# Two-block network: retention, gated convolution and feed-forward with adaptive modulation

A Trainium2 kernel in Tile, and a series of changes to it. Each change is traced through the code, then its result is given.

The kernel runs a retention block over 1024 tokens with 256 context tokens, a feed-forward block, a gated convolution block and a second feed-forward block. Each float32 operand of the large products is split into a high and a low float32r half, `mm3` accumulates three matmuls per product in PSUM, and many of the large products follow seven-product block schemes (`strassen`, `by_tokens`). Small pieces of side work, such as norms, operand building, `ada_next` batches and `finish`, wait in the deque `hooks`, and `unit_done` pops them between products. Tiles come from `up` (38 units), `tp` (13), `ep` (6, replaced by 12 in `lp` after `close`) and eight PSUM banks, and intermediate results go through DRAM tiles. Tile draws every semaphore from the data dependencies and hands out slots at first write, in code order per tag.

## The inputs

The reference program's inputs, by name, type and shape:

~~~text
x: float32 [1, 1024, 1024]
c: float32 [1, 1024]
ctx: float32 [1, 256, 1024]
c_ctx: float32 [1024]
ada_w: float32 [2, 1024, 6144]
ada_b: float32 [2, 6144]
norm_mix: float32 [2, 1024]
norm_ffn: float32 [2, 1024]
ret_w_qkvg: float32 [1, 1024, 6144]
ret_w_o: float32 [1, 2048, 1024]
conv_w_in: float32 [1, 1024, 3072]
conv_w: float32 [1, 3, 1024]
conv_w_out: float32 [1, 1024, 1024]
ffn_w1: float32 [2, 1024, 2816]
ffn_w3: float32 [2, 1024, 2816]
ffn_w2: float32 [2, 2816, 1024]
final_norm: float32 [1024]
~~~

## The kernel

This version passes the check below.

~~~python
from collections import deque
from contextlib import ExitStack
import numpy as np
import concourse.bass as bass
import concourse.tile as tile
from concourse import mybir
from concourse._compat import with_exitstack
from concourse.masks import make_identity
F32 = mybir.dt.float32
F32R = mybir.dt.float32r
I32 = mybir.dt.int32
AF = mybir.ActivationFunctionType
ALU = mybir.AluOpType
P = 128
D = 1024
T = 1024
CTX = 256
TB = 512
NTB = T // TB
KT = D // P
HEADS = 4
DK = 256
DV = 512
NCH = T // P
NCX = CTX // P
FH = 2816
FT = FH // P
EPS = 1e-6
R_O = ((0, 6), (6, 6), (12, 4))
R_F = ((0, 6), (6, 6), (12, 6), (18, 4))
R_C = ((0, 4), (4, 4))
C_ADAB = 0
C_NMIX = 96
C_NFFN = 112
C_FIN = 128
C_CONV = 136
N_COLS = 160
N_UNITS = 38
N_EXTRA = 6
N_TILES = 13
@with_exitstack
def hybrid_kernel(ctx: ExitStack, tc: tile.TileContext, a: dict):
    nc = tc.nc
    const = ctx.enter_context(tc.tile_pool(name="const", bufs=1))
    up = ctx.enter_context(tc.tile_pool(name="up", bufs=N_UNITS))
    tp = ctx.enter_context(tc.tile_pool(name="tp", bufs=N_TILES))
    sm = ctx.enter_context(tc.tile_pool(name="sm", bufs=4))
    dr = ctx.enter_context(tc.tile_pool(name="dr", bufs=1, space=bass.MemoryType.DRAM))
    pp = ctx.enter_context(
        tc.tile_pool(name="pp", bufs=8, space=bass.MemoryType.PSUM, reuse_waits="tile")
    )
    def unit():
        return up.tile([P, 2, 512], F32R, tag="u", name="u")
    def raw():
        return up.tile([P, 1024], F32, tag="u", name="raw")
    def ttile():
        return tp.tile([P, 512], F32, tag="t", name="tt")
    first_phase = ExitStack()
    extra = {"e": first_phase.enter_context(tc.tile_pool(name="ep", bufs=N_EXTRA))}
    def raw2():
        return extra["e"].tile([P, 1024], F32, tag="e", name="raw2")
    def next_phase():
        first_phase.close()
        extra["l"] = ctx.enter_context(tc.tile_pool(name="lp", bufs=2 * N_EXTRA))
    def ttile2():
        return extra["l"].tile([P, 512], F32, tag="l", name="t2")
    def bank():
        return pp.tile([P, 512], F32, tag="p", name="ps")
    cols = const.tile([P, N_COLS], F32, name="cols")
    nc.sync.dma_start(cols, a["cols"])
    cc = const.tile([P, KT, 2], F32, name="cc")
    nc.sync.dma_start(cc, a["cc"])
    sc = const.tile([P, KT, 2], F32, name="sc")
    nc.scalar.activation(sc, cc, AF.Silu)
    ident = const.tile([P, P], F32, name="ident")
    make_identity(nc, ident)
    ones = const.tile([P, P], F32, name="ones")
    nc.vector.memset(ones, 1.0)
    hooks = deque()
    def unit_done(n=1):
        for _ in range(n):
            if hooks:
                hooks.popleft()()
    def flush():
        while hooks:
            hooks.popleft()()
    def nothing():
        pass
    def split(dst_hi, dst_lo, src, eng=None):
        nc.scalar.copy(dst_hi, src)
        (eng or nc.vector).tensor_sub(dst_lo, src, dst_hi.bitcast(F32))
    def mm3(ps, w_hi, w_lo, x_hi, x_lo, first, last, group=True):
        kw = {} if group else {"skip_group_check": True}
        nc.tensor.matmul(ps, w_hi, x_lo, start=first, stop=False, **kw)
        nc.tensor.matmul(ps, w_lo, x_hi, start=False, stop=False, **kw)
        nc.tensor.matmul(ps, w_hi, x_hi, start=False, stop=last, **kw)
    def rsqrt(dst, v, n):
        s = sm.tile([P, 8], I32, tag="rs_i", name="rs_i")
        nc.vector.tensor_scalar(
            s[:, :n], v.bitcast(I32), 1, None, op0=ALU.logical_shift_right
        )
        nc.vector.tensor_scalar(
            dst.bitcast(I32), s[:, :n], -1, 1597463007, op0=ALU.mult, op1=ALU.add
        )
        for _ in range(3):
            u = sm.tile([P, 8], F32, tag="rs_u", name="rs_u")
            nc.vector.tensor_tensor(u[:, :n], dst, dst, op=ALU.mult)
            nc.vector.scalar_tensor_tensor(
                u[:, :n], u[:, :n], -0.5, v, op0=ALU.mult, op1=ALU.mult
            )
            nc.vector.scalar_tensor_tensor(
                dst, u[:, :n], 1.5, dst, op0=ALU.add, op1=ALU.mult
            )
    def to_scale(s, gain):
        nc.vector.scalar_tensor_tensor(s, s, 1.0, gain, op0=ALU.add, op1=ALU.mult)
    def ada_raw(i, b):
        out = []
        for half in range(2):
            r = raw()
            nc.sync.dma_start(r, a["ada_w"][i, b, :, half * 1024 : (half + 1) * 1024])
            out += [r[:, k * 256 : (k + 1) * 256] for k in range(4)]
        return out
    mods = {
        (i, n): const.tile([P, KT], F32, name=f"ada_{i}_{n}")
        for i, n in ((0, 2), (0, 4), (0, 3), (0, 5), (1, 1), (1, 0), (1, 2), (1, 4), (1, 3), (1, 5))
    }
    gains = {(0, 4): C_NFFN, (1, 1): C_NMIX + 8, (1, 4): C_NFFN + 8}
    todo = deque((i, n, b) for i, n in mods for b in range(4))
    def ada_next():
        if not todo:
            return
        i, n, b = todo.popleft()
        r = ada_raw(i, n * 4 + b)
        box = []
        def rows(k0, k1):
            if k0 == 0:
                box.append(ttile()[:, :256])
                nc.vector.tensor_scalar(box[0], r[0], sc[:, 0, 0:1], None, op0=ALU.mult)
            for kt in range(max(k0, 1), k1):
                nc.vector.scalar_tensor_tensor(
                    box[0], r[kt], sc[:, kt, 0:1], box[0], op0=ALU.mult, op1=ALU.add
                )
        def over_partitions():
            ps = bank()
            for j in range(2):
                nc.tensor.matmul(
                    ps[:, j : j + 1], box[0][:, j * P : (j + 1) * P], ones[:, 0:1],
                    start=True, stop=True,
                )
            o = C_ADAB + i * 48 + n * 8 + b * 2
            out = mods[i, n][:, b * 2 : b * 2 + 2]
            nc.vector.tensor_tensor(out, ps[:, :2], cols[:, o : o + 2], op=ALU.add)
            if (i, n) in gains:
                to_scale(out, cols[:, gains[i, n] + b * 2 : gains[i, n] + b * 2 + 2])
        hooks.extend([nothing] + [lambda k=k: rows(k, k + 2) for k in range(0, KT, 2)])
        hooks.extend([nothing, over_partitions])
    def urgent(work):
        hooks.extendleft(reversed(work))
    def ada_both(i, chunk, mid=nothing):
        cps = bank()
        for half in range(2):
            ps = bank()
            for e in range(2):
                r = ada_raw(i, chunk * 4 + half * 2 + e)
                for kt in range(KT):
                    nc.tensor.matmul(
                        ps[:2, e * 256 : (e + 1) * 256], sc[:, kt], r[kt],
                        start=kt == 0, stop=kt == KT - 1,
                    )
            row = ttile()
            nc.scalar.copy(row[:2], ps[:2])
            if half == 0:
                mid()
            for n in range(4):
                c = half * 4 + n
                nc.tensor.transpose(
                    cps[:, 2 * c : 2 * c + 2], row[:2, n * P : (n + 1) * P], ident[:2, :2]
                )
        out = const.tile([P, KT, 2], F32, name=f"adab_{i}_{chunk}")
        o = C_ADAB + i * 48 + chunk * 8
        nc.vector.tensor_tensor(
            out, cps[:, : 2 * KT].rearrange("p (k v) -> p k v", v=2),
            cols[:, o : o + 8].unsqueeze(2).to_broadcast([P, KT, 2]), op=ALU.add,
        )
        return out
    def sq_add(acc, h, first, n=512, eng=nc.vector):
        if first:
            nc.scalar.activation(acc[:, :n], h, AF.Square)
        else:
            s = ttile()
            nc.scalar.activation(s[:, :n], h, AF.Square)
            eng.tensor_tensor(acc[:, :n], acc[:, :n], s[:, :n], op=ALU.add)
    def rstd_diag(acc, n):
        nb = n // P
        ps = bank()
        for j in range(nb):
            nc.tensor.matmul(
                ps[:, j : j + 1], acc[:, j * P : (j + 1) * P], ones[:, 0:1],
                start=True, stop=True,
            )
        v = sm.tile([P, 8], F32, tag="rs_v", name="rs_v")
        nc.vector.tensor_scalar(
            v[:, :nb], ps[:, :nb], 1.0 / D, EPS, op0=ALU.mult, op1=ALU.add
        )
        y = sm.tile([P, 8], F32, tag="rs_y", name="rs_y")
        rsqrt(y[:, :nb], v[:, :nb], nb)
        dg = ttile()
        for j in range(nb):
            nc.vector.tensor_scalar(
                dg[:, j * P : (j + 1) * P], ident, y[:, j : j + 1], None, op0=ALU.mult
            )
        return dg
    def spread(dg, n):
        rb = bank()
        nc.tensor.matmul(rb[:, :n], ones, dg[:, :n], start=True, stop=True)
        return rb
    def modulated(dst_hi, dst_lo, h, s, sh, rb, n, eng=None):
        nc.vector.scalar_tensor_tensor(
            h, h, s, rb[:, :n], op0=ALU.mult, op1=ALU.mult
        )
        if eng is None:
            nc.scalar.activation(dst_hi, h, AF.Identity, bias=sh)
            nc.vector.scalar_tensor_tensor(
                dst_lo, h, sh, dst_hi.bitcast(F32), op0=ALU.add, op1=ALU.subtract
            )
        else:
            nc.scalar.activation(h, h, AF.Identity, bias=sh)
            split(dst_hi, dst_lo, h, eng)
    def load_raw(src, nk, alloc=raw):
        out = []
        for j in range(2):
            r = alloc()
            nc.sync.dma_start(r[:, : nk * P], src[:, j * nk * P : (j + 1) * nk * P])
            out.append(r)
        return out
    def load_pair(src, nk, other=()):
        raws = load_raw(src, nk)
        out = {}
        u, used = None, 4
        for j in range(2):
            kt = 0
            while kt < nk:
                if used == 4:
                    u, used = unit(), 0
                n = min(4 - used, nk - kt)
                s = slice(used * P, (used + n) * P)
                split(
                    u[:, 0, s], u[:, 1, s], raws[j][:, kt * P : (kt + n) * P],
                    nc.gpsimd if len(out) // 4 in other else nc.vector,
                )
                for k in range(n):
                    c = slice((used + k) * P, (used + k + 1) * P)
                    out[kt + k, j] = (u[:, 0, c], u[:, 1, c])
                used += n
                kt += n
        return out
    def product(xs, w, nk, tb, j):
        ps = bank()
        for kt in range(nk):
            x = xs[kt, tb]
            mm3(ps, *w[kt, j], x[:, 0], x[:, 1], kt == 0, kt == nk - 1)
        return ps
    def linear(xs, nk, blocks, tokens_first=False, between=None, pops=1):
        def one(w, tb, consume):
            for j in range(2):
                consume(j, tb, product(xs, w, nk, tb, j), False)
                unit_done(pops)
        ws = {}
        def weights(n):
            if n < len(blocks) and n not in ws:
                src = blocks[n][0]
                ws[n] = src if isinstance(src, dict) else load_pair(src, nk)
        weights(0)
        if tokens_first:
            for tb in range(NTB):
                for n, (_, consume, *_) in enumerate(blocks):
                    weights(n + 1)
                    one(ws[n], tb, consume)
                if between is not None:
                    between(tb)
        else:
            for n, (_, consume, *_) in enumerate(blocks):
                weights(n + 1)
                for tb in range(NTB):
                    one(ws[n], tb, consume)
    def from_dram(xs, src, k0, n, tbs=range(NTB)):
        for tb in tbs:
            for k in range(n):
                if (k, tb) not in xs:
                    t = ttile()
                    nc.sync.dma_start(t, src(k0 + k, tb))
                    x = unit()
                    split(x[:, 0], x[:, 1], t)
                    xs[k, tb] = x
    S_X = {4: "21-11", 5: "22", 2: "11", 3: "12-22", 1: "11+22", 6: "11+12", 7: "21+22"}
    S_W = {4: "22", 5: "11+12", 2: "21+22", 3: "11", 1: "11+22", 6: "21-11", 7: "12-22"}
    S_ORDER = (4, 5, 2, 3, 1, 6, 7)
    S_AHEAD = 4
    def combined(parts, name, eng):
        if len(name) == 2:
            return parts[name]
        t = ttile()
        op = ALU.add if name[2] == "+" else ALU.subtract
        eng.tensor_tensor(t, parts[name[:2]], parts[name[3:]], op=op)
        return t
    def s_operand(xs, b, n, kt):
        name = S_X[n]
        parts = {f"{i + 1}{j + 1}": (kt + 4 * i, j) for i in range(2) for j in range(2)}
        if name in parts and parts[name] in xs:
            return xs[parts[name]]
        t = combined(
            {k: b[v] for k, v in parts.items()}, name, nc.gpsimd if kt % 2 else nc.vector
        )
        u = unit()
        split(u[:, 0], u[:, 1], t)
        return u
    def strassen(xc, blocks, tail, alloc=raw):
        seq = [(p, n) for p in range(len(blocks)) for n in S_ORDER]
        raws, ws = {}, {}
        def load(p):
            if p < len(blocks) and p not in raws:
                r = load_raw(blocks[p][0], KT, alloc)
                raws[p] = {
                    f"{j + 1}{i + 1}": r[j][:, i * 512 : (i + 1) * 512]
                    for i in range(2) for j in range(2)
                }
        def weight(i):
            if i < len(seq):
                p, n = seq[i]
                t = combined(raws[p], S_W[n], nc.vector)
                u = unit()
                split(u[:, 0], u[:, 1], t)
                ws[i] = u
        ahead = [lambda: load(0)] + [lambda i=i: weight(i) for i in range(S_AHEAD)]
        return ahead, lambda: strassen_products(xc, blocks, tail, seq, ws, load, weight)
    def strassen_products(xc, blocks, tail, seq, ws, load, weight):
        banks, m = {}, {}
        for i, (p, n) in enumerate(seq):
            consume = blocks[p][1]
            if n == S_ORDER[0]:
                load(p + 1)
                blocks[p][2]()
            if i == len(seq) - tail[0]:
                tail[1]()
            while i not in ws:
                hooks.popleft()()
            weight(i + S_AHEAD)
            first = {4: "v", 5: "z", 1: "x", 6: "y"}.get(n)
            where = first or {2: "v", 3: "z", 7: "x"}[n]
            if first:
                banks[where] = bank()
            ps, w = banks[where], ws.pop(i)
            for kt in range(4):
                c = slice(kt * P, (kt + 1) * P)
                x = xc[n][kt]
                mm3(
                    ps, w[:, 0, c], w[:, 1, c], x[:, 0], x[:, 1],
                    first is not None and kt == 0, kt == 3, False,
                )
            if n in (4, 5, 1):
                m[n] = ttile()
                nc.scalar.copy(m[n], ps)
            if n == 2:
                consume(1, 0, ps, False)
            if n == 3:
                consume(0, 1, ps, False)
                nc.vector.tensor_sub(m[4], m[4], m[5])
                nc.vector.tensor_add(m[5], m[4], ps)
                nc.vector.tensor_sub(m[5], m[5], banks["v"])
            if n == 1:
                nc.vector.tensor_add(m[5], m[5], m[1])
            if n == 6:
                nc.vector.tensor_add(m[5], m[5], ps)
                consume(1, 1, m[5], True)
            if n == 7:
                nc.vector.tensor_add(m[4], m[4], ps)
                consume(0, 0, m[4], True)
            unit_done()
    def spilled(name, *counts, shape=(P, 512)):
        if not counts:
            return dr.tile(list(shape), F32, name=name)
        return [spilled(f"{name}_{i}", *counts[1:], shape=shape) for i in range(counts[0])]
    q_d = spilled("q_d", HEADS, 2, NTB)
    k_d = spilled("k_d", HEADS, (NCH + NCX) // 2)
    v_d = spilled("v_d", HEADS, NCH + NCX)
    g_d = spilled("g_d", HEADS, NCH)
    s_d = spilled("s_d", HEADS, NTB)
    og_d = spilled("og_d", HEADS, NTB, shape=(P, 4, 512))
    u_d = spilled("u_d", FT, NTB)
    h_d = spilled("h_d", KT, NTB)
    def piece(src):
        out = []
        for e in range(2):
            r = raw2()
            nc.sync.dma_start(r, src[:, e * 1024 : (e + 1) * 1024])
            out += [r[:, :512], r[:, 512:]]
        return out
    def in_parts(src):
        u = unit()
        split(u[:, 0], u[:, 1], src)
        return u
    ct = [ttile() for _ in range(KT // 2)]
    for t, src in zip(ct, a["cxT"]):
        nc.scalar.dma_start(t, src)
    ch = [ct[kt // 2][:, (kt % 2) * CTX : (kt % 2 + 1) * CTX] for kt in range(KT)]
    acc = ttile()
    for kt, h in enumerate(ch):
        sq_add(acc, h, kt == 0, CTX)
    box = {}
    s1 = ada_both(0, 1, lambda: box.update(dg=rstd_diag(acc, CTX)))
    to_scale(s1, cols[:, C_NMIX : C_NMIX + 8].unsqueeze(2).to_broadcast([P, KT, 2]))
    ctx_blocks = [a["w_kc"][0, j] for j in range(2)]
    ctx_blocks += [a["w_v"][h // 2, h % 2] for h in range(HEADS)]
    c_raws, c_ws = {}, {}
    def ctx_load(n):
        if n < 2 * len(ctx_blocks):
            c_raws[n] = piece(ctx_blocks[n // 2][n % 2])
    def ctx_weight(b, kt):
        if b < len(ctx_blocks):
            c_ws[b, kt] = in_parts(c_raws[2 * b + kt // 4][kt % 4])
    def middle():
        rb = spread(box["dg"], CTX)
        for kt, h in enumerate(ch):
            nc.vector.scalar_tensor_tensor(
                h, h, s1[:, kt, 1:2], rb[:, :CTX], op0=ALU.mult, op1=ALU.mult
            )
        ctx_load(0)
        ctx_load(1)
        for kt in range(4):
            ctx_weight(0, kt)
    sh1 = ada_both(0, 0, middle)
    ac = {}
    for kt, h in enumerate(ch):
        if kt % 2 == 0:
            x = unit()
        ac[kt] = x[:, :, (kt % 2) * CTX : (kt % 2 + 1) * CTX]
        sh = sh1[:, kt, 1:2]
        nc.scalar.activation(ac[kt][:, 0], h, AF.Identity, bias=sh)
        nc.vector.scalar_tensor_tensor(
            ac[kt][:, 1], h, sh, ac[kt][:, 0].bitcast(F32), op0=ALU.add, op1=ALU.subtract
        )
    xr = [raw() for _ in range(KT)]
    xt = {(kt, tb): xr[kt][:, tb * TB : (tb + 1) * TB] for kt in range(KT) for tb in range(NTB)}
    xc = {n: {} for n in S_ORDER}
    def load_x(tb):
        for kt in range(KT):
            nc.sync.dma_start(xt[kt, tb], a["xT"][kt, tb])
    def x_hooks(tb):
        box = {}
        def sq(k2):
            if k2 == 0:
                box["acc"] = ttile()
            for kt in (2 * k2, 2 * k2 + 1):
                sq_add(box["acc"], xt[kt, tb], kt == 0, TB, nc.gpsimd)
        def diag():
            box["dg"] = rstd_diag(box["acc"], TB)
        def mod(k2):
            if k2 == 0:
                box["rb"] = spread(box["dg"], TB)
            for kt in (2 * k2, 2 * k2 + 1):
                h = xt[kt, tb]
                nc.vector.scalar_tensor_tensor(
                    h, h, s1[:, kt, 0:1], box["rb"], op0=ALU.mult, op1=ALU.mult
                )
                nc.scalar.activation(h, h, AF.Identity, bias=sh1[:, kt, 0:1])
        return (
            [lambda k2=k2: sq(k2) for k2 in range(4)],
            [nothing, diag, nothing] + [lambda k2=k2: mod(k2) for k2 in range(4)],
        )
    def x_operand(n, kt):
        xc[n][kt] = s_operand({}, xt, n, kt)
    def operand_hooks(n):
        return [lambda kt=kt: x_operand(n, kt) for kt in range(4)]
    kdec = const.tile([P, HEADS, NCH + NCX, 2], F32, name="kdec")
    nc.scalar.dma_start(kdec, a["kdec"])
    odec = const.tile([P, HEADS, 2], F32, name="odec")
    nc.scalar.dma_start(odec, a["odec"])
    lg = [
        [float(np.float32(np.log1p(-np.exp2(-e - h)))) for e in (5.0, 5.5)]
        for h in range(HEADS)
    ]
    steps = NCX + NCH
    vs, qh, kh, sh, st, s_hl, part, loaded, gates = {}, {}, {}, {}, {}, {}, {}, {}, {}
    ss = [sm.tile([P, NCH], F32, name=f"ss{h}", bufs=1) for h in range(HEADS)]
    ys = [sm.tile([P, NCH], F32, name=f"ys{h}", bufs=1) for h in range(HEADS)]
    def chunk(n, d):
        return NCH + n if n < NCX else (n - NCX if d == 0 else NCH + NCX - 1 - n)
    def get(key, src):
        if key not in loaded:
            t = ttile()
            nc.sync.dma_start(t, src)
            loaded[key] = t
    def load_update(h, n, d):
        c = chunk(n, d)
        get(("k", h, c // 2, d), k_d[h][c // 2])
        get(("v", h, c), v_d[h][c])
    def load_read(h, n, d):
        c = chunk(n, d)
        for m in range(2):
            get(("q", h, c // 4, m), q_d[h][m][c // 4])
        if d == 0:
            get(("s", h, c // 4), s_d[h][c // 4])
            get(("v", h, c), v_d[h][c])
    def value(h, c):
        if (h, c) not in vs:
            v = loaded["v", h, c]
            t = unit()
            nc.scalar.copy(t[:, 0], v)
            nc.gpsimd.tensor_sub(t[:, 1], v, t[:, 0].bitcast(F32))
            vs[h, c] = t
    def prepare_update(h, n, d):
        c = chunk(n, d)
        k = loaded["k", h, c // 2, d][:, (c % 2) * DK : (c % 2 + 1) * DK]
        kd = kdec[:, h, c, d : d + 1]
        t = tp.tile([P, 2, DK], F32R, tag="t", name="kh")
        nc.scalar.activation(t[:, 0], k, AF.Copy, scale=kd)
        nc.vector.scalar_tensor_tensor(
            t[:, 1], k, kd, t[:, 0].bitcast(F32), op0=ALU.mult, op1=ALU.subtract
        )
        kh[h, n, d] = t
        value(h, c)
    def prepare_read(h, n, d):
        if d == 0:
            value(h, chunk(n, d))
    def prepare_queries(h, n, d):
        c = chunk(n, d)
        if (h, c // 4) not in qh:
            qh[h, c // 4] = []
            for m in range(2):
                t = unit()
                split(t[:, 0], t[:, 1], loaded["q", h, c // 4, m])
                qh[h, c // 4].append(t)
        if d == 0 and (h, c // 4) not in sh:
            t = unit()
            split(t[:, 0], t[:, 1], loaded["s", h, c // 4])
            sh[h, c // 4] = t
    def update(h, n, d):
        c = chunk(n, d)
        if n == 0:
            st[d] = [bank(), bank()]
        v, k = vs[h, c], kh[h, n, d]
        for m in range(2):
            mm3(
                st[d][m], k[:, 0, m * P : (m + 1) * P], k[:, 1, m * P : (m + 1) * P],
                v[:, 0], v[:, 1], n == 0, True, n == 0,
            )
        if n >= NCX - 1:
            f = float(np.exp((n - NCX + 1) * P * lg[h][d]))
            s_hl[d] = []
            for m in range(2):
                s = unit()
                nc.scalar.activation(s[:, 0], st[d][m], AF.Copy, scale=f)
                nc.vector.scalar_tensor_tensor(
                    s[:, 1], st[d][m], f, s[:, 0].bitcast(F32),
                    op0=ALU.mult, op1=ALU.subtract,
                )
                s_hl[d].append(s)
    def read(h, n, d):
        c = chunk(n, d)
        q = qh[h, c // 4]
        t0 = slice((c % 4) * P, (c % 4 + 1) * P)
        ops = bank()
        for m in range(2):
            mm3(
                ops, q[m][:, 0, t0], q[m][:, 1, t0],
                s_hl[d][m][:, 0], s_hl[d][m][:, 1], m == 0, m == 1 and d == 1,
            )
        if d == 0:
            v, s = vs[h, c], sh[h, c // 4]
            mm3(ops, s[:, 0, t0], s[:, 1, t0], v[:, 0], v[:, 1], False, True)
        od = odec[:, h, d : d + 1]
        if (h, c) not in part:
            ob = ttile2()
            nc.scalar.activation(ob, ops, AF.Copy, scale=od)
            part[h, c] = ob
            return
        o = part[h, c]
        nc.vector.scalar_tensor_tensor(o, ops, od, o, op0=ALU.mult, op1=ALU.add)
        sq = ttile()
        nc.scalar.activation(sq, o, AF.Square, accum_out=ss[h][:, c : c + 1])
    def rms(h):
        vv = sm.tile([P, 8], F32, tag="rs_v", name="rs_v")
        nc.vector.tensor_scalar(vv, ss[h], 1.0 / DV, EPS, op0=ALU.mult, op1=ALU.add)
        rsqrt(ys[h], vv, NCH)
    def gate(h, c):
        if c < NCH:
            gt = ttile()
            nc.sync.dma_start(gt, g_d[h][c])
            gates[h, c] = gt
    def finish(h, c):
        gt = gates[h, c]
        nc.vector.scalar_tensor_tensor(
            gt, part[h, c], ys[h][:, c : c + 1], gt, op0=ALU.mult, op1=ALU.mult
        )
        ot = bank()
        for b in range(4):
            nc.tensor.transpose(ot[:, b * P : (b + 1) * P], gt[:, b * P : (b + 1) * P], ident)
        og = ttile()
        nc.scalar.copy(og, ot)
        t0 = (c % 4) * P
        nc.scalar.dma_start(
            og_d[h][c // 4][:, :, t0 : t0 + P], og.rearrange("p (b t) -> p b t", b=4)
        )
        gate(h, c + 2)
    def og_of(k, tb):
        return og_d[k // 4][tb][:, k % 4]
    seq = [(None, (0, 0))]
    for h in range(HEADS):
        for n in range(1, steps):
            nxt = (h, n) if n < steps - 1 else ((h + 1, 0) if h + 1 < HEADS else None)
            seq.append(((h, n) if n >= NCX else None, nxt))
    def ahead(i, on_read, on_update, d):
        if i < len(seq):
            if seq[i][0] is not None:
                on_read(*seq[i][0], d)
            if seq[i][1] is not None:
                on_update(*seq[i][1], d)
    def start():
        for i in range(3):
            for d in range(2):
                ahead(i, load_read, load_update, d)
        for d in range(2):
            ahead(0, prepare_read, prepare_update, d)
    def no_update(h, n, d):
        pass
    def ctx_out(b, t, ps):
        out = ttile()
        nc.scalar.copy(out, ps)
        if b >= 2:
            nc.scalar.dma_start(v_d[b - 2][NCH + t], out)
            return
        for e in range(2):
            nc.scalar.dma_start(
                k_d[2 * b + e][NCH // 2][:, t * DK : (t + 1) * DK], out[:, e * DK : (e + 1) * DK]
            )
    def ctx_layer(tail):
        load_x(0)
        ctx_load(2)
        load_x(1)
        for kt in range(4, KT):
            ctx_weight(0, kt)
        for b in range(len(ctx_blocks)):
            ps = [bank() for _ in range(NCX)]
            if b == len(ctx_blocks) - 1:
                urgent(tail)
            for kt in range(KT):
                if kt % 4 == 0:
                    ctx_load(2 * b + 3 + kt // 4)
                ctx_weight(b + 1, kt)
                w = c_ws.pop((b, kt))
                for t in range(NCX):
                    x = ac[kt][:, :, t * P : (t + 1) * P]
                    mm3(ps[t], x[:, 0], x[:, 1], w[:, 0], w[:, 1], kt == 0, kt == KT - 1)
                if kt % 2 == 1:
                    unit_done(2 if b > 1 and kt % 4 == 1 else 1)
            for t in range(NCX):
                ctx_out(b, t, ps[t])
    T_ORDER = (4, 2, 6, 3, 5, 1, 7)
    T_PIECE = {4: "22", 2: "21", 6: "11", 5: "12"}
    def by_tokens(blocks):
        seq = [(p, n) for p in range(len(blocks)) for n in T_ORDER]
        raws, ws = {}, {}
        def load(i):
            if i < len(seq) and seq[i][1] in T_PIECE:
                p, n = seq[i]
                name = T_PIECE[n]
                raws[p, name] = piece(blocks[p][0][int(name[0]) - 1, int(name[1]) - 1])
        def weight(i, kt):
            if i < len(seq):
                p, n = seq[i]
                parts = {k: r[kt] for (b, k), r in raws.items() if b == p}
                ws[i, kt] = in_parts(combined(parts, S_W[n], nc.vector))
        def loads():
            load(0)
            load(1)
        ahead = [loads] + [lambda kt=kt: weight(0, kt) for kt in range(4)]
        return ahead, lambda at={}: by_tokens_products(blocks, seq, ws, load, weight, at)
    def by_tokens_products(blocks, seq, ws, load, weight, at):
        banks, pa, pb = {}, {}, {}
        for i, (p, n) in enumerate(seq):
            if i in at:
                at[i]()
            load(i + 2)
            while len(xc[n]) < 4 or len(ws) < 4:
                hooks.popleft()()
            consume = blocks[p][1]
            w = [ws.pop((i, kt)) for kt in range(4)]
            for t in range(4):
                weight(i + 1, t)
                own = n in (4, 6, 3, 1)
                if own:
                    banks[t] = bank()
                ps = banks[t]
                for kt in range(4):
                    x = xc[n][kt][:, :, t * P : (t + 1) * P]
                    mm3(
                        ps, x[:, 0], x[:, 1], w[kt][:, 0], w[kt][:, 1],
                        own and kt == 0, kt == 3, False,
                    )
                if n == 4:
                    pa[t] = ttile()
                    nc.scalar.copy(pa[t], ps)
                if n == 2:
                    consume(1, t, ps, False)
                    pb[t] = ttile()
                    nc.vector.tensor_sub(pb[t], pa[t], ps)
                if n in (6, 3, 1):
                    nc.vector.tensor_add(pb[t], pb[t], ps)
                if n in (3, 7):
                    nc.vector.tensor_add(pa[t], pa[t], ps)
                if n == 5:
                    consume(0, 4 + t, ps, False)
                    nc.vector.tensor_sub(pa[t], pa[t], ps)
                if n == 1:
                    consume(1, 4 + t, pb[t], True)
                if n == 7:
                    consume(0, t, pa[t], True)
                unit_done()
            blocks[p][2](n)
    def turned(h, c0, k2):
        ps = bank()
        for e in range(2):
            for m in range(2):
                o = e * DK + m * P
                nc.tensor.transpose(ps[:, o : o + P], k2[m][:, e * P : (e + 1) * P], ident)
        t = ttile()
        nc.scalar.copy(t, ps)
        nc.scalar.dma_start(k_d[h][c0 // 2], t)
    def scores(h, tb, qs, ks):
        ps = bank()
        for c in range(4):
            o = c * P
            for m in range(2):
                nc.tensor.matmul(
                    ps[:, o : o + P], ks[m][:, o : o + P], qs[m][:, o : o + P],
                    start=m == 0, stop=m == 1,
                )
        t = ttile()
        nc.vector.tensor_tensor(
            t.rearrange("p (c i) -> p c i", c=4), ps.rearrange("p (c i) -> p c i", c=4),
            mask[:, h].unsqueeze(1).to_broadcast([P, 4, P]), op=ALU.mult,
        )
        nc.scalar.dma_start(s_d[h][tb], t)
    rope = {}
    def load_rope():
        rope["t"] = [raw(), raw()]
        for e in range(2):
            nc.scalar.dma_start(rope["t"][e], a["rope"][:, e])
        mask_t = ttile()
        nc.scalar.dma_start(mask_t, a["mask"])
        rope["mask"] = mask_t.rearrange("p (h i) -> p h i", h=HEADS)
    def rotary(alloc, done):
        early = {}
        def consume(j, tb, ps, own):
            cos, sin = (r[:, tb * TB : (tb + 1) * TB] for r in rope["t"])
            if not own:
                early[tb] = ttile(), ttile()
                for t, f in zip(early[tb], (cos, sin)):
                    nc.vector.tensor_tensor(t, ps, f, op=ALU.mult)
                return
            c, s = early.pop(tb)
            t = ttile()
            nc.gpsimd.tensor_tensor(t, ps, sin if j else cos, op=ALU.mult)
            nc.gpsimd.tensor_tensor(ps, ps, cos if j else sin, op=ALU.mult)
            def sums():
                r = alloc()
                out = [r[:, :TB], r[:, TB:]]
                if j:
                    nc.vector.tensor_sub(out[0], c, t)
                    nc.vector.tensor_add(out[1], s, ps)
                else:
                    nc.vector.tensor_sub(out[0], t, s)
                    nc.vector.tensor_add(out[1], ps, c)
                done(tb, out)
            urgent([nothing, sums])
        return consume
    def head_blocks(h):
        qs = {}
        def queries(tb, out):
            qs[tb] = out
            for m in range(2):
                nc.scalar.dma_start(q_d[h][m][tb], out[m])
        def keys(tb, ks):
            def both():
                for e in range(2):
                    turned(h, tb * 4 + e * 2, [k[:, e * 2 * P : (e + 1) * 2 * P] for k in ks])
            hooks.extend([lambda: scores(h, tb, qs[tb], ks), both])
        return [
            (a["w_q"][h], rotary(raw2, queries), nothing),
            (a["w_k"][h], rotary(raw, keys), nothing),
        ]
    def valued(p):
        def consume(j, c, ps, own):
            t = ps
            if not own:
                t = ttile()
                nc.scalar.copy(t, ps)
            nc.scalar.dma_start(v_d[2 * p + j][c], t)
        return consume
    def gated(p):
        def consume(j, c, ps, own):
            t = ps if own else ttile()
            nc.scalar.activation(t, ps, AF.Silu)
            nc.scalar.dma_start(g_d[2 * p + j][c], t)
        return consume
    def between(n):
        if n in (4, 6, 5, 7):
            ada_next()
    (sq0, mod0), (sq1, mod1) = x_hooks(0), x_hooks(1)
    hooks.extend(sq0 + mod0)
    for f, g in zip(sq1, operand_hooks(4)):
        hooks.extend([f, g])
    hooks.extend(operand_hooks(2) + mod1)
    for n in T_ORDER[2:]:
        hooks.extend(operand_hooks(n))
    v_ahead, v_products = by_tokens(
        [(a["w_v"][p], valued(p), between if p else lambda n: None) for p in range(2)]
    )
    qk_ahead, qk_products = strassen(
        xc, [x for h in range(HEADS) for x in head_blocks(h)], (S_AHEAD, lambda: urgent(g_ahead)), raw2
    )
    g_ahead, g_products = by_tokens([(a["w_g"][p], gated(p), between) for p in range(2)])
    last = 2 * len(T_ORDER) - 1
    def close():
        next_phase()
        start()
    ctx_layer(v_ahead)
    v_products({last - 1: load_rope, last: lambda: urgent(qk_ahead)})
    mask = rope["mask"]
    qk_products()
    rope.clear()
    g_products({last: close})
    xs_first = {}
    for i, (r, _) in enumerate(seq):
        for d in range(2):
            ahead(i, read, update, d)
            ahead(i + 1, prepare_read, prepare_update, d)
            ahead(i + 2, prepare_queries, no_update, d)
            ahead(i + 3, load_read, load_update, d)
            unit_done()
            if i == len(seq) - 3 + d:
                from_dram(xs_first, og_of, 0, 3 + 3 * d, (0,))
        if r is not None and r[1] == steps - 1:
            h = r[0]
            rms(h)
            for c in range(2):
                gate(h, c)
            hooks.append(nothing)
            hooks.extend(lambda h=h, c=c: finish(h, c) for c in range(NCH))
    n_first = R_O[0][1]
    w_first = load_pair(a["w_o"][:, : n_first * 256], n_first)
    from_dram(xs_first, og_of, 0, n_first)
    first = {}
    for n in range(4):
        first[n // 2, n % 2] = product(xs_first, w_first, n_first, n // 2, n % 2)
        unit_done(3 if n == 0 else 2)
    flush()
    H = {}
    def out_proj(src, ranges, w, gate, consume, residual, keep=True, pre=None, early=None):
        accs = [ttile() for _ in range(NTB)]
        o = 0
        for r, (k0, n) in enumerate(ranges):
            final = r == len(ranges) - 1
            blocks = []
            for pr in range(4):
                def add(j, tb, ps, _, pr=pr, r=r, final=final):
                    kt = pr * 2 + j
                    if j == 0 and tb == 0 and not final:
                        ada_next()
                    if r == 0:
                        H[kt, tb] = ttile2() if kt < N_EXTRA else ttile()
                        nc.sync.dma_start(H[kt, tb], residual(kt, tb))
                    h = H[kt, tb]
                    nc.vector.scalar_tensor_tensor(
                        h, ps, gate[:, kt : kt + 1], h, op0=ALU.mult, op1=ALU.add
                    )
                    if final:
                        sq_add(accs[tb], h, kt == 0)
                        if keep:
                            nc.scalar.dma_start(h_d[kt][tb], h)
                blocks.append([w[:, o : o + n * 256], add])
                o += n * 256
            if r == 0 and pre is not None:
                xs, ready = pre
                for (tb, j), ps in ready.items():
                    blocks[0][1](j, tb, ps, False)
                blocks.pop(0)
            else:
                xs = early if r == 0 and early is not None else {}
                blocks[0][0] = load_pair(blocks[0][0], n)
                from_dram(xs, src, k0, n)
            def between(tb):
                flush()
                box = []
                def diag():
                    box.append(rstd_diag(accs[tb], TB))
                def tiles():
                    consume(tb, spread(box[0], TB))
                hooks.extend([diag] + [nothing] * (1 - tb) + [tiles])
            linear(xs, n, blocks, final, between if final else None, 1 if final else 2)
    def h_of(kt, tb):
        return h_d[kt][tb]
    def u_of(k, tb):
        return u_d[k][tb]
    def modulator(xs, s, sh):
        def consume(tb, rb):
            for kt in range(KT):
                x = unit()
                modulated(
                    x[:, 0], x[:, 1], H[kt, tb], s[:, kt : kt + 1], sh[:, kt : kt + 1], rb, TB,
                    nc.gpsimd if kt % 3 == 1 else nc.vector,
                )
                xs[kt, tb] = x
        return consume
    def up_layer(xs, blocks, n_plain, tail):
        tiles = dict(H)
        xc = {}
        def operand(n):
            xc[n] = [s_operand(xs, tiles, n, kt) for kt in range(4)]
        hooks.extend(lambda n=n: operand(n) for n in (4, 3, 1, 6))
        linear(xs, KT, blocks[:n_plain], True)
        flush()
        for n in (5, 2, 7):
            operand(n)
        ahead, products = strassen(xc, blocks[n_plain:], (7, lambda: hooks.extend(tail)))
        for f in ahead:
            f()
        products()
        flush()
    def ffn(i, xs, consume, keep):
        sv = {}
        def pair(pr):
            def act(j, tb, ps, own):
                t = ps if own else ttile()
                nc.scalar.activation(t, ps, AF.Silu)
                sv[pr, j, tb] = t
            def mul(j, tb, ps, own):
                t = sv.pop((pr, j, tb))
                nc.vector.tensor_tensor(t, t, ps, op=ALU.mult)
                nc.scalar.dma_start(u_d[pr * 2 + j][tb], t)
            return [(a["w1"][i, pr], act, ada_next if pr % 2 else nothing), (a["w3"][i, pr], mul, nothing)]
        early = {}
        n = R_F[0][1]
        tail = [
            lambda: from_dram(early, u_of, 0, 4, (0,)),
            lambda: from_dram(early, u_of, 0, n, (0,)),
            lambda: from_dram(early, u_of, 0, n),
        ]
        up_layer(xs, [x for pr in range(FT // 2) for x in pair(pr)], 2, tail)
        out_proj(u_of, R_F, a[f"w2_{i}"], mods[i, 5], consume, h_of, keep, early=early)
    fx = {}
    out_proj(
        og_of, R_O, a["w_o"], mods[0, 2], modulator(fx, mods[0, 4], mods[0, 3]),
        lambda kt, tb: a["xT"][kt, tb], pre=(xs_first, first),
    )
    xs = {}
    ffn(0, fx, modulator(xs, mods[1, 1], mods[1, 0]), True)
    def conv_tap(k, ft):
        o = C_CONV + k * 8 + ft
        return cols[:, o : o + 1]
    cx = {}
    def conv_blocks(pr):
        def gates_c(j, tb, ps, own):
            t = ps
            if not own:
                t = ttile()
                nc.scalar.copy(t, ps)
            cx[pr, j, tb] = t
        def gated_x(j, tb, ps, own):
            t = cx[pr, j, tb]
            nc.vector.tensor_tensor(t, t, ps, op=ALU.mult)
        def conv(j, tb, ps, own):
            ft = pr * 2 + j
            y = ttile()
            x, other = cx[pr, j, tb], cx[pr, j, 1 - tb]
            nc.scalar.activation(y, x, AF.Copy, scale=conv_tap(1, ft))
            pieces = [(0, y[:, 1:], x[:, : TB - 1]), (2, y[:, : TB - 1], x[:, 1:])]
            if tb == 0:
                pieces.append((2, y[:, TB - 1 :], other[:, :1]))
            else:
                pieces.append((0, y[:, :1], other[:, TB - 1 :]))
            for k, dst, src in pieces:
                nc.vector.scalar_tensor_tensor(
                    dst, src, conv_tap(k, ft), dst, op0=ALU.mult, op1=ALU.add
                )
            nc.vector.tensor_tensor(y, y, ps, op=ALU.mult)
            nc.scalar.dma_start(u_d[ft][tb], y)
        return [
            (a["w_ci"][1, pr], gates_c, nothing), (a["w_ci"][2, pr], gated_x, nothing),
            (a["w_ci"][0, pr], conv, nothing),
        ]
    early = {}
    n = R_C[0][1]
    tail = [
        lambda: from_dram(early, u_of, 0, n, (0,)),
        lambda: from_dram(early, u_of, 0, n),
    ]
    up_layer(xs, [x for pr in range(4) for x in conv_blocks(pr)], 2, tail)
    fx = {}
    out_proj(
        u_of, R_C, a["w_co"], mods[1, 2], modulator(fx, mods[1, 4], mods[1, 3]), h_of, early=early
    )
    def result(tb, rb):
        for kt in range(KT):
            t = ttile()
            nc.vector.scalar_tensor_tensor(
                t, H[kt, tb], cols[:, C_FIN + kt : C_FIN + kt + 1], rb,
                op0=ALU.mult, op1=ALU.mult,
            )
            nc.sync.dma_start(a["outT"][kt * P : (kt + 1) * P, tb * TB : (tb + 1) * TB], t)
    ffn(1, fx, result, False)
    flush()
def _constants():
    tok = np.arange(T)
    n = DK // 4
    freqs = (10000.0 ** (-np.arange(n) / n)).astype(np.float32)
    ang = np.concatenate(
        [pos.astype(np.float32)[None] * freqs[:, None] for pos in (tok // 64, tok % 64)]
    ).astype(np.float64)
    rope = np.stack([np.cos(ang), np.sin(ang)], axis=1)
    h = np.arange(HEADS)
    lf = np.log1p(-np.exp2(-5.0 - h)).astype(np.float32).astype(np.float64)
    lb = np.log1p(-np.exp2(-5.5 - h)).astype(np.float32).astype(np.float64)
    scale = DK**-0.5
    p = np.arange(P)
    kdec = np.zeros((P, HEADS, NCH + NCX, 2), np.float64)
    for c in range(NCH):
        i = (c * P + p)[:, None]
        kdec[:, :, c, 0] = np.exp(-(i + 1) * lf) * scale
        kdec[:, :, c, 1] = np.exp((i - T) * lb) * scale
    for c in range(NCX):
        i = (c * P + p)[:, None]
        kdec[:, :, NCH + c, 0] = np.exp((CTX - 1 - i) * lf) * scale
        kdec[:, :, NCH + c, 1] = np.exp(i * lb) * scale
    odec = np.stack([np.exp((p[:, None] + 1) * lf), np.exp((P - p[:, None]) * lb)], axis=2)
    j, i = p[:, None, None], p[None, None, :]
    both = np.where(j < i, 1.0, np.where(j == i, 2.0, np.exp((j - i) * (lf + lb)[None, :, None])))
    mask = both * np.exp(-(j + 1) * lf[None, :, None]) * scale
    return {
        "rope": rope.astype(np.float32),
        "kdec": kdec.astype(np.float32),
        "odec": odec.astype(np.float32),
        "mask": mask.astype(np.float32).reshape(P, -1),
    }
def _blocks(w, nk):
    return w.reshape(nk, P, -1, 2, P).transpose(2, 1, 3, 0, 4).reshape(-1, P, nk * 256)
def _col(v):
    return v.reshape(-1, KT, P).transpose(2, 0, 1).reshape(P, -1)
def _layout(i):
    w = i["ret_w_qkvg"][0]
    perm = np.arange(DK).reshape(2, 2, DK // 4).transpose(1, 0, 2).reshape(-1)
    wq = [w[:, h * DK : (h + 1) * DK][:, perm] for h in range(HEADS)]
    wk = [w[:, D + h * DK : D + (h + 1) * DK][:, perm] for h in range(HEADS)]
    def pieces(x):
        x = x.reshape(2, 4, P, -1, 2, 512).transpose(3, 4, 0, 2, 1, 5)
        return x.reshape(-1, 2, 2, P, 2048)
    def rows(w2, ranges):
        return np.concatenate(
            [
                _blocks(w2[k0 * P : (k0 + n) * P], n).transpose(1, 0, 2).reshape(P, -1)
                for k0, n in ranges
            ], axis=1,
        )
    arrays = {
        "xT": i["x"][0].reshape(NTB, TB, KT, P).transpose(2, 0, 3, 1),
        "cxT": i["ctx"][0].reshape(CTX, KT // 2, 2, P).transpose(1, 3, 2, 0)
        .reshape(KT // 2, P, 2 * CTX),
        "cc": np.stack([_col(i["c"][0]), _col(i["c_ctx"])], axis=2),
        "cols": np.concatenate(
            [_col(i["ada_b"]), _col(i["norm_mix"]), _col(i["norm_ffn"]), _col(i["final_norm"]),
             _col(i["conv_w"][0])], axis=1,
        ),
        "ada_w": np.stack(
            [x.reshape(KT, P, -1, 256).transpose(2, 1, 0, 3).reshape(-1, P, KT * 256)
             for x in i["ada_w"]]
        ),
        "w_q": np.concatenate([_blocks(x, KT) for x in wq]),
        "w_k": np.concatenate([_blocks(x, KT) for x in wk]),
        "w_kc": pieces(np.concatenate(wk, axis=1)),
        "w_v": pieces(w[:, 2 * D : 4 * D]),
        "w_g": pieces(w[:, 4 * D :]),
        "w_o": rows(i["ret_w_o"][0], R_O),
        "w1": np.stack([_blocks(x, KT) for x in i["ffn_w1"]]),
        "w3": np.stack([_blocks(x, KT) for x in i["ffn_w3"]]),
        "w2_0": rows(i["ffn_w2"][0], R_F),
        "w2_1": rows(i["ffn_w2"][1], R_F),
        "w_ci": _blocks(i["conv_w_in"][0], KT).reshape(3, 4, P, KT * 256),
        "w_co": rows(i["conv_w_out"][0], R_C),
    }
    arrays.update(_constants())
    return {k: np.ascontiguousarray(v) for k, v in arrays.items()}
def kernel(**inputs):
    import concourse.bacc as bacc
    from concourse.bass_utils import run_bass_kernel_spmd
    given = _layout({k: np.asarray(v) for k, v in inputs.items()})
    nc = bacc.Bacc("TRN2", target_bir_lowering=False, num_devices=1)
    arrays, aps = {}, {}
    for name, v in given.items():
        arrays[f"in_{name}"] = v
        aps[name] = nc.dram_tensor(
            f"in_{name}", v.shape, mybir.dt.from_np(v.dtype), kind="ExternalInput"
        ).ap()
    aps["outT"] = nc.dram_tensor("out_T", (D, T), F32, kind="ExternalOutput").ap()
    with tile.TileContext(nc) as tc:
        hybrid_kernel(tc, aps)
    r = run_bass_kernel_spmd(nc, [arrays], core_ids=[0])
    return np.ascontiguousarray(r.results[0]["out_T"].T)[None]
~~~

## The check

Each version is built for the chip and then run in the instruction-level simulator with its race detector on. The run must end, and the outputs must be finite and agree with the reference within bounds. A version can fail by a data race (a PSUM bank conflict among them), a semaphore race, a deadlock, NaN or inf, wrong values, a read of memory that it has not written, or a refusal by the build. The simulator fills memory that was never written with NaN and refuses most reads of bytes that still belong to an earlier tile. Tile gives a tile its slot at its first write; tiles of one tag take their slots in the order in which the code first writes them, while other ready work may be reordered; a deadlock over slots is found when the kernel is built.

## Change 1, to the kernel above

~~~diff
--- before.py
+++ after.py
@@ -465,7 +465,7 @@
                 nc.scalar.activation(h, h, AF.Identity, bias=sh1[:, kt, 0:1])
         return (
             [lambda k2=k2: sq(k2) for k2 in range(4)],
-            [nothing, diag, nothing] + [lambda k2=k2: mod(k2) for k2 in range(4)],
+            [nothing, diag, nothing, nothing] + [lambda k2=k2: mod(k2) for k2 in range(4)],
         )
     def x_operand(n, kt):
         xc[n][kt] = s_operand({}, xt, n, kt)
~~~

The change adds a second `nothing` after `diag` to the hooks that `x_hooks` returns, so each `mod` step is popped one pop later after `diag`. Two things are to be checked: whether the `t` slot that `box["dg"]` holds until `spread` leaves `tp` able to serve the tiles first written meanwhile, and whether every `xc[n]` is complete when `by_tokens_products` multiplies with it.

`diag` writes the diagonal tile at hook 6 for `tb` 0 and hook 26 for `tb` 1, and `mod(0)` reads it through `spread` at hooks 9 and 29. `ctx_layer` pops 4, 4, 6, 6 and 6 hooks in b = 0 to 4. Between hooks 6 and 9 only the two `out` tiles of b = 1 are first written in `tp`. Between hooks 26 and 29 come four `out` tiles of b = 4 and 5, then two `combined` tiles, `pa[0]` and `pa[1]` in the first value product. With the diagonal that is nine of 13 slots, even if none returns.

The x hooks number 52. In b = 5 five of six pops go to `v_ahead`, so 27 x hooks are done when `v_products` starts. `xc[4]` ends at hook 20 and `xc[2]` at 24. At i = 2 hook 35 has run, `xc[6]` (33 to 36) has three entries, and `while len(xc[n]) < 4 or len(ws) < 4:` pops the fourth. Four pops per product then finish `xc[3]` at 40, `xc[5]` at 44, `xc[1]` at 48 and `xc[7]` at 52, each before its product.

Verdict: it passes the check.

Result: the version passed the check.

## Change 2, to the kernel above

~~~diff
--- before.py
+++ after.py
@@ -781,10 +781,11 @@
             for m in range(2):
                 nc.scalar.dma_start(q_d[h][m][tb], out[m])
         def keys(tb, ks):
-            def both():
-                for e in range(2):
-                    turned(h, tb * 4 + e * 2, [k[:, e * 2 * P : (e + 1) * 2 * P] for k in ks])
-            hooks.extend([lambda: scores(h, tb, qs[tb], ks), both])
+            hooks.append(nothing)
+            hooks.append(lambda: scores(h, tb, qs[tb], ks))
+            for e in range(2):
+                part = [k[:, e * 2 * P : (e + 1) * 2 * P] for k in ks]
+                hooks.append(lambda e=e, part=part: turned(h, tb * 4 + e * 2, part))
         return [
             (a["w_q"][h], rotary(raw2, queries), nothing),
             (a["w_k"][h], rotary(raw, keys), nothing),
~~~

The change replaces the single `both` hook in `keys` by one `turned` hook per half and queues a `nothing` ahead of `scores`. Two things are to be checked: whether all `scores` and `turned` hooks have run before `close` ends the `ep` pool, and whether `scores` releases the query tiles in the six `ep` slots in time for the `raw2` tiles written after them.

Once two `sums` and two `nothing` hooks are taken out, a block's seven pops leave three for older hooks. A head of two blocks retires six, while `keys` now queues eight. Eleven are left when `qk_products` ends, and head 3 adds eight at the start of `g_products`. Four pops per product clear these 19 by i = 4. `close` runs at i = 13, so the first place holds.

When `loads` of `g_ahead` runs, `scores` is pending for head 1's last token block and for both blocks of heads 2 and 3, so five query tiles sit in `ep`. `loads` needs four slots for "22" and "21". One is free, and the `scores` popped at i = 0 and i = 1 return two. The second half of "21" then faces three query tiles and three pieces that later weights still read.

The next query to leave is head 2's, through the `scores` popped at i = 2. Its bank follows that product's `banks[0]`, whose first matmul needs `weight(2, 0)`, "21-11". Piece "11" is first written after the waiting half of "21". The circle is closed and nothing can move.

Verdict: it deadlocks.

Result: the version deadlocked.

~~~text
DeadlockException: Deadlock detected!
Tile raw2_3821 (needed by I-3822, InstDMACopy from kernel.py::395) is waiting for a slot of tag 'e' of pool 'ep' (bufs=6); all of that tag's slots are held by raw2_3416, raw2_3745, raw2_3770, raw2_3815, raw2_3817, raw2_3819.
If the tiles on a line above must be live at the same time, raise bufs= for their tag or give some of them another tag.
  line 1105, in kernel: with tile.TileContext(nc) as tc:
~~~

## Change 3, on top of change 1

~~~diff
--- before.py
+++ after.py
@@ -604,17 +604,20 @@
         gate(h, c + 2)
     def og_of(k, tb):
         return og_d[k // 4][tb][:, k % 4]
-    seq = [(None, (0, 0))]
+    seq = [(None, [(0, n) for n in range(NCX)])]
     for h in range(HEADS):
-        for n in range(1, steps):
-            nxt = (h, n) if n < steps - 1 else ((h + 1, 0) if h + 1 < HEADS else None)
-            seq.append(((h, n) if n >= NCX else None, nxt))
+        for n in range(NCX, steps):
+            if n < steps - 1:
+                nxt = [(h, n)]
+            else:
+                nxt = [(h + 1, m) for m in range(NCX)] if h + 1 < HEADS else []
+            seq.append(((h, n), nxt))
     def ahead(i, on_read, on_update, d):
         if i < len(seq):
             if seq[i][0] is not None:
                 on_read(*seq[i][0], d)
-            if seq[i][1] is not None:
-                on_update(*seq[i][1], d)
+            for u in seq[i][1]:
+                on_update(*u, d)
     def start():
         for i in range(3):
             for d in range(2):
@@ -831,6 +834,7 @@
     rope.clear()
     g_products({last: close})
     xs_first = {}
+    n_first = R_O[0][1]
     for i, (r, _) in enumerate(seq):
         for d in range(2):
             ahead(i, read, update, d)
@@ -838,7 +842,9 @@
             ahead(i + 2, prepare_queries, no_update, d)
             ahead(i + 3, load_read, load_update, d)
             unit_done()
-            if i == len(seq) - 3 + d:
+            if i == len(seq) - 5 + d:
+                if d == 0:
+                    w_first = load_pair(a["w_o"][:, : n_first * 256], n_first)
                 from_dram(xs_first, og_of, 0, 3 + 3 * d, (0,))
         if r is not None and r[1] == steps - 1:
             h = r[0]
@@ -847,8 +853,6 @@
                 gate(h, c)
             hooks.append(nothing)
             hooks.extend(lambda h=h, c=c: finish(h, c) for c in range(NCH))
-    n_first = R_O[0][1]
-    w_first = load_pair(a["w_o"][:, : n_first * 256], n_first)
     from_dram(xs_first, og_of, 0, n_first)
     first = {}
     for n in range(4):
~~~

The change folds both context updates of a head into one `seq` entry, so `seq` shortens, and moves the `w_first` load into the loop. Two things are to be checked: whether the 13 `tp` slots serve the loads of `start` and the `kh` tiles in first-write order without a circular wait, and whether `up` has units for `w_first` while `vs`, `qh`, `sh` and `s_hl` are live.

`start` loads entries 0 to 2 before any `kh`. Entry 0 takes two context "k" tiles and the values of chunks 8 and 9: four. Entry 1 is now the first read and takes four "q", one "s", two "k" and the values of chunks 0 and 7: nine. Entry 2 adds chunks 1 and 6. That is 15 tiles of tag `t`, where the version it starts from loaded 13.

`value` can copy chunks 8 and 9 into units and return two slots. Thirteen loads then fill all 13, and the first `kh` waits. The "k" tiles leave only through `kh` tiles. The other "v" tiles, the "q" and the "s" leave through units of `value` and `prepare_queries`, which are first written after the `s_hl` units of `update(0, 1, 0)`. Those are read out of `st`, and `st` is accumulated from the waiting `kh`. The circle is closed.

The units themselves suffice: at most 18 for `vs`, `qh`, `sh` and `s_hl`, two raws, three for `w_first` and six operands make 29 of 38.

Verdict: it deadlocks.

Result: the version deadlocked.

~~~text
DeadlockException: Deadlock detected!
Tile kh_5243 (needed by I-5244, InstActivation from kernel.py::516) is waiting for a slot of tag 't' of pool 'tp' (bufs=13); all of that tag's slots are held by tt_5213, tt_5219, tt_5221, tt_5223, tt_5225, tt_5227, tt_5229, tt_5231, tt_5233, tt_5235, tt_5237, tt_5239, tt_5241.
If the tiles on a line above must be live at the same time, raise bufs= for their tag or give some of them another tag.
  line 1108, in kernel: with tile.TileContext(nc) as tc:
~~~

## Change 4, to the kernel above

~~~diff
--- before.py
+++ after.py
@@ -340,8 +340,8 @@
             if n == S_ORDER[0]:
                 load(p + 1)
                 blocks[p][2]()
-            if i == len(seq) - tail[0]:
-                tail[1]()
+            if i == len(seq) - S_AHEAD:
+                tail()
             while i not in ws:
                 hooks.popleft()()
             weight(i + S_AHEAD)
@@ -463,10 +463,8 @@
                     h, h, s1[:, kt, 0:1], box["rb"], op0=ALU.mult, op1=ALU.mult
                 )
                 nc.scalar.activation(h, h, AF.Identity, bias=sh1[:, kt, 0:1])
-        return (
-            [lambda k2=k2: sq(k2) for k2 in range(4)],
-            [nothing, diag, nothing] + [lambda k2=k2: mod(k2) for k2 in range(4)],
-        )
+        out = [lambda k2=k2: sq(k2) for k2 in range(4)] + [diag]
+        return out + [lambda k2=k2: mod(k2) for k2 in range(4)]
     def x_operand(n, kt):
         xc[n][kt] = s_operand({}, xt, n, kt)
     def operand_hooks(n):
@@ -762,17 +760,15 @@
             t = ttile()
             nc.gpsimd.tensor_tensor(t, ps, sin if j else cos, op=ALU.mult)
             nc.gpsimd.tensor_tensor(ps, ps, cos if j else sin, op=ALU.mult)
-            def sums():
-                r = alloc()
-                out = [r[:, :TB], r[:, TB:]]
-                if j:
-                    nc.vector.tensor_sub(out[0], c, t)
-                    nc.vector.tensor_add(out[1], s, ps)
-                else:
-                    nc.vector.tensor_sub(out[0], t, s)
-                    nc.vector.tensor_add(out[1], ps, c)
-                done(tb, out)
-            urgent([nothing, sums])
+            r = alloc()
+            out = [r[:, :TB], r[:, TB:]]
+            if j:
+                nc.vector.tensor_sub(out[0], c, t)
+                nc.vector.tensor_add(out[1], s, ps)
+            else:
+                nc.vector.tensor_sub(out[0], t, s)
+                nc.vector.tensor_add(out[1], ps, c)
+            done(tb, out)
         return consume
     def head_blocks(h):
         qs = {}
@@ -781,10 +777,11 @@
             for m in range(2):
                 nc.scalar.dma_start(q_d[h][m][tb], out[m])
         def keys(tb, ks):
-            def both():
-                for e in range(2):
-                    turned(h, tb * 4 + e * 2, [k[:, e * 2 * P : (e + 1) * 2 * P] for k in ks])
-            hooks.extend([lambda: scores(h, tb, qs[tb], ks), both])
+            hooks.append(nothing)
+            hooks.append(lambda: scores(h, tb, qs[tb], ks))
+            for e in range(2):
+                part = [k[:, e * 2 * P : (e + 1) * 2 * P] for k in ks]
+                hooks.append(lambda e=e, part=part: turned(h, tb * 4 + e * 2, part))
         return [
             (a["w_q"][h], rotary(raw2, queries), nothing),
             (a["w_k"][h], rotary(raw, keys), nothing),
@@ -806,22 +803,20 @@
     def between(n):
         if n in (4, 6, 5, 7):
             ada_next()
-    (sq0, mod0), (sq1, mod1) = x_hooks(0), x_hooks(1)
-    hooks.extend(sq0 + mod0)
-    for f, g in zip(sq1, operand_hooks(4)):
-        hooks.extend([f, g])
-    hooks.extend(operand_hooks(2) + mod1)
-    for n in T_ORDER[2:]:
-        hooks.extend(operand_hooks(n))
+    for tb in range(NTB):
+        hooks.extend(x_hooks(tb))
+        for n in ((4, 2), (6, 3, 5, 1, 7))[tb]:
+            hooks.extend(operand_hooks(n))
     v_ahead, v_products = by_tokens(
         [(a["w_v"][p], valued(p), between if p else lambda n: None) for p in range(2)]
     )
     qk_ahead, qk_products = strassen(
-        xc, [x for h in range(HEADS) for x in head_blocks(h)], (S_AHEAD, lambda: urgent(g_ahead)), raw2
+        xc, [x for h in range(HEADS) for x in head_blocks(h)], lambda: urgent(g_ahead), raw2
     )
     g_ahead, g_products = by_tokens([(a["w_g"][p], gated(p), between) for p in range(2)])
     last = 2 * len(T_ORDER) - 1
     def close():
+        flush()
         next_phase()
         start()
     ctx_layer(v_ahead)
@@ -830,6 +825,7 @@
     qk_products()
     rope.clear()
     g_products({last: close})
+    flush()
     xs_first = {}
     for i, (r, _) in enumerate(seq):
         for d in range(2):
@@ -922,7 +918,7 @@
         flush()
         for n in (5, 2, 7):
             operand(n)
-        ahead, products = strassen(xc, blocks[n_plain:], (7, lambda: hooks.extend(tail)))
+        ahead, products = strassen(xc, blocks[n_plain:], lambda: hooks.extend(tail))
         for f in ahead:
             f()
         products()
~~~

The change drops several hook delays, runs the rotary sums inline, splits the `keys` hooks, regroups the `x_hooks`, fixes the tail at `S_AHEAD` and adds two `flush` calls. Two things are to be checked: whether each `operand_hooks` entry follows the `mod` steps of all `xt` tiles it reads, and whether query tiles awaiting `scores` leave the six `ep` slots free for later `raw2` tiles.

The nine hooks of `tb` 0 (four `sq`, `diag`, four `mod`) stand ahead of operands 4 and 2, and the nine of `tb` 1 ahead of 6, 3, 5, 1 and 7. `S_X[4]` is "21-11" and `S_X[2]` is "11", which name only token block 0. The other five name "12" or "22". The deque keeps this order, so all eight `mod` tiles of a token block precede their readers.

With the sums inline, a head has 14 pops for eight queued hooks. A key block starts with two raws in use, two being loaded and two queries: six slots. A query block starts with one query left, and its `scores` is popped at n = 3, before n = 6 writes the next. `loads` adds four pieces to head 3's two queries: six. `load(2)` wants two more. The `scores` at i = 0, t = 1 frees one for the first half of "11". The `scores` at i = 1, t = 1 frees the other: its bank is the eighth counted from `banks[0]`, and it precedes `weight(2, 2)`, the first reader of the second half.

Verdict: it passes the check.

Result: the version passed the check.

## Change 5, on top of change 4

~~~diff
--- before.py
+++ after.py
@@ -264,7 +264,7 @@
         def one(w, tb, consume):
             for j in range(2):
                 consume(j, tb, product(xs, w, nk, tb, j), False)
-                unit_done(pops)
+                unit_done()
         ws = {}
         def weights(n):
             if n < len(blocks) and n not in ws:
@@ -861,8 +861,6 @@
             for pr in range(4):
                 def add(j, tb, ps, _, pr=pr, r=r, final=final):
                     kt = pr * 2 + j
-                    if j == 0 and tb == 0 and not final:
-                        ada_next()
                     if r == 0:
                         H[kt, tb] = ttile2() if kt < N_EXTRA else ttile()
                         nc.sync.dma_start(H[kt, tb], residual(kt, tb))
@@ -893,7 +891,9 @@
                 def tiles():
                     consume(tb, spread(box[0], TB))
                 hooks.extend([diag] + [nothing] * (1 - tb) + [tiles])
-            linear(xs, n, blocks, final, between if final else None, 1 if final else 2)
+            linear(xs, n, blocks, final, between if final else None)
+            if not final:
+                ada_next()
     def h_of(kt, tb):
         return h_d[kt][tb]
     def u_of(k, tb):
@@ -934,7 +934,7 @@
                 t = sv.pop((pr, j, tb))
                 nc.vector.tensor_tensor(t, t, ps, op=ALU.mult)
                 nc.scalar.dma_start(u_d[pr * 2 + j][tb], t)
-            return [(a["w1"][i, pr], act, ada_next if pr % 2 else nothing), (a["w3"][i, pr], mul, nothing)]
+            return [(a["w1"][i, pr], act, ada_next), (a["w3"][i, pr], mul, nothing)]
         early = {}
         n = R_F[0][1]
         tail = [
@@ -982,8 +982,8 @@
             nc.vector.tensor_tensor(y, y, ps, op=ALU.mult)
             nc.scalar.dma_start(u_d[ft][tb], y)
         return [
-            (a["w_ci"][1, pr], gates_c, nothing), (a["w_ci"][2, pr], gated_x, nothing),
-            (a["w_ci"][0, pr], conv, nothing),
+            (a["w_ci"][1, pr], gates_c, ada_next), (a["w_ci"][2, pr], gated_x, nothing),
+            (a["w_ci"][0, pr], conv, ada_next),
         ]
     early = {}
     n = R_C[0][1]
~~~

The change calls `ada_next` once per non-final range in `out_proj`, for every `ffn` pair and in two `conv_blocks` entries, and pops one hook per product in `linear`. Two things are to be checked: whether all four batches of `mods[1, 3]` are written before the `modulator` after the convolution reads them, and whether `tp` serves the tiles of the additional `ada_next` hooks inside `strassen_products`.

`todo` lists the batches in the order of `mods`, four each, so `(1, 2)` ends at batch 28, `(1, 4)` at 32 and `(1, 3)` at 36. The value and gate products call `ada_next` 12 times. The first `out_proj` has two non-final ranges: 14. In `ffn(0, ...)` the first pair runs in `linear`, which drops its third element into `*_`, and the other ten pairs call it: 24. `R_F` has three non-final ranges: 27. Of the conv entries, pair 0's `gates_c` also runs in `linear`, so seven calls remain: 34. Range 0 of `R_C` makes 35.

The final range's `between` then queues the hooks that run `modulator(fx, mods[1, 4], mods[1, 3])`. Batch 36 holds columns 6 and 7 of `mods[1, 3]`, and nothing has written them. At kt = 6 the `bias=sh` of `modulated` reads such a column.

In `tp`, a call queues seven hooks and a block pops seven, so one `box` tile is live at a time. With four `cx`, three `m`, one `combined` and one `y`, that is ten of 13. The unwritten bias is a fault on a chip as well.

Verdict: it reads memory that it has not written, or goes out of bounds.

Result: the version read memory that it had not written, or went out of bounds.

~~~text
RuntimeError: Attempt to read data for sbuf tensor ada_1_3_96 (id: 19) accessed memory that's uninitialized
~~~

## Change 6, on top of change 1

~~~diff
--- before.py
+++ after.py
@@ -487,7 +487,7 @@
         return NCH + n if n < NCX else (n - NCX if d == 0 else NCH + NCX - 1 - n)
     def get(key, src):
         if key not in loaded:
-            t = ttile()
+            t = ttile2() if key[0] == "v" else ttile()
             nc.sync.dma_start(t, src)
             loaded[key] = t
     def load_update(h, n, d):
@@ -604,17 +604,20 @@
         gate(h, c + 2)
     def og_of(k, tb):
         return og_d[k // 4][tb][:, k % 4]
-    seq = [(None, (0, 0))]
+    seq = [(None, [(0, n) for n in range(NCX)])]
     for h in range(HEADS):
-        for n in range(1, steps):
-            nxt = (h, n) if n < steps - 1 else ((h + 1, 0) if h + 1 < HEADS else None)
-            seq.append(((h, n) if n >= NCX else None, nxt))
+        for n in range(NCX, steps):
+            if n < steps - 1:
+                nxt = [(h, n)]
+            else:
+                nxt = [(h + 1, m) for m in range(NCX)] if h + 1 < HEADS else []
+            seq.append(((h, n), nxt))
     def ahead(i, on_read, on_update, d):
         if i < len(seq):
             if seq[i][0] is not None:
                 on_read(*seq[i][0], d)
-            if seq[i][1] is not None:
-                on_update(*seq[i][1], d)
+            for u in seq[i][1]:
+                on_update(*u, d)
     def start():
         for i in range(3):
             for d in range(2):
@@ -831,6 +834,7 @@
     rope.clear()
     g_products({last: close})
     xs_first = {}
+    n_first = R_O[0][1]
     for i, (r, _) in enumerate(seq):
         for d in range(2):
             ahead(i, read, update, d)
@@ -838,7 +842,9 @@
             ahead(i + 2, prepare_queries, no_update, d)
             ahead(i + 3, load_read, load_update, d)
             unit_done()
-            if i == len(seq) - 3 + d:
+            if i == len(seq) - 5 + d:
+                if d == 0:
+                    w_first = load_pair(a["w_o"][:, : n_first * 256], n_first)
                 from_dram(xs_first, og_of, 0, 3 + 3 * d, (0,))
         if r is not None and r[1] == steps - 1:
             h = r[0]
~~~

The change groups both context updates of a head in one `seq` entry, loads value tiles through `ttile2`, and adds an earlier `w_first` load while keeping the later one. Two things are to be checked: whether the 12 `lp` slots serve value tiles and `part` tiles in first-write order without a circular wait, and whether `up` has slots for both `w_first` loads beside the live units.

At the end of a head's n = 9 entry `lp` holds eight `part` tiles and the next head's value tiles of chunks 1, 6, 2 and 5: all 12 slots. The next first writes are part 0, value 3, part 7 and value 4. Four releases need none of them. `value` of chunks 1 and 6 waits in tag order only for the `s_hl` units of that entry's updates, and `finish(h, 0)` and `finish(h, 1)` read their `part` with `ys` and a `gt` that `gate` already requested. Parts 1 and 6 follow as chunks 2 and 5 are copied out, and no further value is loaded until n = 6. From n = 7 to 9 eight parts and four values fill 12, each pair copied out before the next is loaded. In `tp`, `start` now puts nine loads and four `kh` into 13.

At i = 28 `up` holds at most eight `vs`, four `qh`, two `sh` and four `s_hl`: 18. The early `w_first` adds two raws and three units, which have no later reader and return once written. Six operand units follow. The second load comes after the loop, when those 18 are no longer read.

Verdict: it passes the check.

Result: the version passed the check.

## Change 7, on top of change 6

~~~diff
--- before.py
+++ after.py
@@ -465,7 +465,7 @@
                 nc.scalar.activation(h, h, AF.Identity, bias=sh1[:, kt, 0:1])
         return (
             [lambda k2=k2: sq(k2) for k2 in range(4)],
-            [nothing, diag, nothing, nothing] + [lambda k2=k2: mod(k2) for k2 in range(4)],
+            [nothing, diag, nothing] + [lambda k2=k2: mod(k2) for k2 in range(4)],
         )
     def x_operand(n, kt):
         xc[n][kt] = s_operand({}, xt, n, kt)
@@ -853,8 +853,6 @@
                 gate(h, c)
             hooks.append(nothing)
             hooks.extend(lambda h=h, c=c: finish(h, c) for c in range(NCH))
-    n_first = R_O[0][1]
-    w_first = load_pair(a["w_o"][:, : n_first * 256], n_first)
     from_dram(xs_first, og_of, 0, n_first)
     first = {}
     for n in range(4):
~~~

The change removes one `nothing` before the `mod` hooks in `x_hooks` and deletes the `w_first` load after the loop, leaving the load inside it. Two things are to be checked: whether every `xc[n]` is complete when `by_tokens_products` uses it, and whether `up` can hold the early `w_first` units until `product` reads them while the remaining reads and updates take their own units.

The x hooks now number 50: `xc[4]` ends at hook 19, `xc[2]` at 23, `xc[6]` at 34, `xc[3]` at 38, `xc[5]` at 42, `xc[1]` at 46 and `xc[7]` at 50. `ctx_layer` pops 32 hooks, five of them from `v_ahead`, so 27 x hooks are done when `v_products` starts. Four pops per product bring the count to 31, 35, 39, 43, 47 and 50 before i = 1 to 6. Each set in `T_ORDER` is therefore whole when its product begins.

The remaining `w_first` load runs at i = 28, d = 0, entry (3, 5). Its 12 column blocks of 128 pack four to a unit, so it takes three units and two raws that return after `split`. `up` then holds at most eight `vs`, four `qh`, two `sh` and four `s_hl`, and `from_dram` adds six operand units: at most 29 of 38. All eight chunks and both query groups already have units. A later update takes two `s_hl` units after that direction's `read` last used the old pair, so the count does not grow. After the loop `product` needs 3 + 12 units.

Verdict: it passes the check.

Result: the version passed the check.
